# A change to a kernel

A Trainium2 kernel in raw Bass. Each change is traced through the code before it is run; then its result is given, and at the end why.

## The inputs

From the reference program:

~~~python
D_MODEL = 1024
BATCH = 1
SEQ = 256
DEPTH = 2
DEC_BATCH = 8
DEC_SEQ = 16
PAST_LEN = 128
CHUNK = 64
H_A = 4
DH_A = 64
H_B = 4
DK_B = 64
DV_B = 128
GATE_RANK = 16
GATE_TAU = 16.0
GLA_BLOCK = 64
H_C = 4
DH_C = 64
H_IDX = 4
D_IDX = 64
TOPK_MAX = 256
D_FF = 2816
SB_BLOCK = 128
DSA_BLOCK = 64
MACARON_W = 0.5
EPS = 1e-6
MIX_WIDTH = H_A * DH_A + H_B * DV_B + H_C * DH_C
IN_COLS = (H_A * DH_A, H_A * DH_A, H_A * DH_A,
           H_B * DK_B, H_B * DK_B, H_B * DV_B, H_B * DV_B, GATE_RANK,
           H_C * DH_C, DH_C, DH_C, H_IDX * D_IDX, D_IDX, H_IDX)
D_IN = sum(IN_COLS)
SPLIT_POINTS = tuple(int(v) for v in np.cumsum(IN_COLS)[:-1])
kernel_name = 'hybrid_stream_encoder_step'
_drawn_inputs = setup_inputs
def setup_inputs(seed: int = 0) -> dict:
    key = jax.random.key(seed)
    ks = jax.random.split(key, 24)
    nrm = lambda k, shape, s: jax.random.normal(k, shape, jnp.float32) * s
    return {
        'x_prompt': nrm(ks[0], (BATCH, SEQ, D_MODEL), 1.0),
        'x_sample': nrm(ks[1], (DEC_BATCH, DEC_SEQ, D_MODEL), 1.0),
        'cache_k_sb': nrm(ks[2], (DEPTH, DEC_BATCH, PAST_LEN, H_A, DH_A), 1.0),
        'cache_v_sb': nrm(ks[3], (DEPTH, DEC_BATCH, PAST_LEN, H_A, DH_A), 1.0),
        'cache_k_dsa': nrm(ks[4], (DEPTH, DEC_BATCH, PAST_LEN, DH_C), 1.0),
        'cache_v_dsa': nrm(ks[5], (DEPTH, DEC_BATCH, PAST_LEN, DH_C), 1.0),
        'cache_k_idx': nrm(ks[6], (DEPTH, DEC_BATCH, PAST_LEN, D_IDX), 1.0),
        'state_gla': nrm(ks[7], (DEPTH, DEC_BATCH, H_B, DK_B, DV_B), 0.5),
        'c_prompt': nrm(ks[8], (BATCH, D_MODEL), 1.0),
        'c_sample': nrm(ks[9], (DEC_BATCH, D_MODEL), 1.0),
        'w_ada': nrm(ks[10], (DEPTH, D_MODEL, 9 * D_MODEL), 0.5 * D_MODEL ** -0.5),
        'b_ada': nrm(ks[11], (DEPTH, 9 * D_MODEL), 0.01),
        'norm_gains': 1.0 + nrm(ks[12], (DEPTH, 6, D_MODEL), 0.05),
        'w_ffn1_in': nrm(ks[13], (DEPTH, D_MODEL, 2 * D_FF), D_MODEL ** -0.5),
        'w_ffn1_out': nrm(ks[14], (DEPTH, D_FF, D_MODEL), D_FF ** -0.5),
        'w_ffn2_in': nrm(ks[15], (DEPTH, D_MODEL, 2 * D_FF), D_MODEL ** -0.5),
        'w_ffn2_out': nrm(ks[16], (DEPTH, D_FF, D_MODEL), D_FF ** -0.5),
        'w_in': nrm(ks[17], (DEPTH, D_MODEL, D_IN), D_MODEL ** -0.5),
        'w_gla_gate': nrm(ks[18], (DEPTH, GATE_RANK, H_B * DK_B), GATE_RANK ** -0.5),
        'b_gla_gate': nrm(ks[19], (DEPTH, H_B * DK_B), 0.1),
        'gla_norm': 1.0 + nrm(ks[20], (DEPTH, H_B * DV_B), 0.05),
        'w_out': nrm(ks[21], (DEPTH, MIX_WIDTH, D_MODEL), MIX_WIDTH ** -0.5),
    }
def setup_inputs(seed=0):
    import zlib
    import numpy as np
    out = dict(_drawn_inputs(seed))
    spreads = {}
    factors = {}
    for name, (base, spread) in spreads.items():
        noise = np.random.default_rng([zlib.crc32(name.encode()), seed]).standard_normal(out[name].shape)
        drawn = base * np.exp(spread * noise) if base else spread * noise
        out[name] = __import__('jax').numpy.asarray(drawn.astype(out[name].dtype))
    for name, factor in factors.items():
        out[name] = (out[name] * factor).astype(out[name].dtype)
    return out
~~~

## The kernel

This version passes the check below. Parts that the changes do not touch are left out, as marked.

~~~python
from contextlib import ExitStack
import concourse.bass as bass
from concourse import mybir
ALU = mybir.AluOpType
ACT = mybir.ActivationFunctionType
F32 = mybir.dt.float32
F32R = mybir.dt.float32r
AX = mybir.AxisListType.X
P = 128
EPS = 1e-6
MACARON_W = 0.5
GATE_TAU = 16.0
# ... lines 13 to 18 left out
        self.sem = ctx.enter_context(nc.semaphore(name))
        self.per_layer, self.step, self.start, self.before = per_layer, step, start, before
    def credit(self, engine):
        engine.sem_inc(self.sem, self.start)
    def at(self, layer, n):
        return layer * (self.per_layer * self.step) + (n * self.step + (self.start + self.before * self.step))
def encoder_program(nc, T):
    x_prompt, x_sample = T["x_prompt"], T["x_sample"]
    _, SEQ, D = x_prompt.shape
    B, S, _ = x_sample.shape
# ... lines 29 to 40 left out
    KD = D // P
# ... lines 42 to 52 left out
    NU = 24
# ... lines 54 to 60 left out
    U_WIN = U_F1OUT + KF // 2
    U_WOUT = U_WIN + NU // 2
    U_F2IN = U_WOUT + KD // 2
# ... lines 64 to 93 left out
        earlier = [k for k in range(m) if ada_order[k] == ada_order[m]]
# ... lines 95 to 97 left out
    with ExitStack() as ctx:
# ... lines 99 to 110 left out
        act_hi = place("act_hi", [P, KD, N], F32R)
        act_lo = place("act_lo", [P, KD, N], F32R)
# ... lines 113 to 217 left out
        dsa_out = nc.alloc_sbuf_tensor_at("dsa_out", [P, 2, N], F32, offset=stage_at + 8192)
# ... lines 219 to 239 left out
        assert U_WOUT % 2 == 1
# ... lines 241 to 254 left out
        sem = lambda name: ctx.enter_context(nc.semaphore(name))
# ... lines 256 to 346 left out
        dsa_hi = sig("dsa_hi", 1)
        dsa_lo = sig("dsa_lo", 1)
        wt_tr = sig("wt_tr", 5)
        wt_ready = sig("wt_ready", 5)
        state_rows_mm = sig("state_rows_mm", 1)
# ... lines 352 to 367 left out
        q_dec_ready = sig("q_dec_ready", 1)
# ... lines 369 to 428 left out
        def _(sp):
# ... lines 430 to 450 left out
            for l in range(DEPTH):
# ... lines 452 to 496 left out
                for u, chunk in enumerate(WOUT_CHUNKS):
                    slot = (U_WOUT + u) % 2
                    slot_free(U_WOUT + u)
# ... lines 500 to 515 left out
        def _(pool):
# ... lines 517 to 560 left out
            for l in range(DEPTH):
# ... lines 562 to 610 left out
                for half in range(2):
                    pool.dma_start(kc_raw[:, :, half, :],
                                   T["cache_k_dsa"][l].rearrange("b p d -> p b d")).then_inc(k_cache_landed.sem, 16)
                    pool.dma_start(ki_raw[:, :, half, :],
                                   T["cache_k_idx"][l].rearrange("b p d -> p b d")).then_inc(k_cache_landed.sem, 16)
                pool.wait_ge(act_ready.sem, act_ready.at(l, 2 * KD))
                pass_gate()
                for half in range(2):
                    pool.dma_start(vc_past[:, :, half, :],
                                   T["cache_v_dsa"][l].rearrange("b p d -> p b d")).then_inc(v_cache_landed[0].sem, 16)
                pool.wait_ge(cum_ready.sem, cum_ready.at(l, 1))
                pool.wait_ge(z_mm.sem, z_mm.at(l, 5))
                pool.wait_ge(u_even.sem, u_even.at(l, 8))
                pool.wait_ge(u_odd.sem, u_odd.at(l, 8))
                for a, b, length in ((0, NP, LP), (NP, N, S)):
                    view = lambda t: t[:, :, a:b].rearrange("p c (n l) -> p c n l", l=length)
                    n = (b - a) // length
                    cum = view(cumdecay)
                    mid = cum[:, :, :, length // 2 - 1:length // 2].broadcast_to([P, 2, n, length])
                    end = cum[:, :, :, length - 1:length].broadcast_to([P, 2, n, length])
                    pool.tensor_tensor(view(k_in), cum, mid, ALU.subtract)
                    ins = pool.tensor_tensor(view(k_out), end, cum, ALU.subtract)
                ins.then_inc(decay_ready.sem, 1)
                q, k = U[:, QB:QB + 2, :], U[:, KB:KB + 2, :]
                pool.tensor_scalar(q, q, QSCALE, None, ALU.mult)
                pool.drain()
                pool.wait_ge(decay_exp.sem, decay_exp.at(l, 1))
                pool.tensor_tensor(k_out, k_out, k, ALU.mult).then_inc(k_out_ready.sem, 1)
                pool.tensor_tensor(k_in[:], k_in[:], k, ALU.mult)
                pool.tensor_tensor(q_in, q_in, q, ALU.mult).then_inc(qk_ready.sem, 1)
                pool.drain()
                by_step = lambda t: t.rearrange("p (g t) -> p g t", t=S)
                place_of = lambda rows, c, half, e: q_dec[rows, c, half, NP:N].rearrange("p (g e t) -> p g e t", e=2, t=S)[:, :, e, :]
                for e in (1, 0):
                    own = slice(64 * e, 64 * e + 64)
                    for half in range(2):
                        seqs = slice(NP + 64 * half, NP + 64 * half + 64)
                        pool.tensor_tensor(place_of(own, 1, half, e), by_step(q[own, 1, seqs]), by_step(decay[own, 1, seqs]), ALU.mult)
                    pool.tensor_tensor(q_dec[own, 1, e, 0:NP], q[own, 1, 0:NP], decay[own, 1, 0:NP], ALU.mult)
                pool.drain()
                for e in (1, 0):
                    own = slice(64 * e, 64 * e + 64)
                    seqs = slice(NP + 64, N)
                    pool.tensor_tensor(place_of(own, 0, 1, e), by_step(q[own, 0, seqs]), by_step(decay[own, 0, seqs]), ALU.mult)
                pool.drain()
                for g in (3, 2, 1, 0):
                    for e in (1, 0):
                        own = slice(64 * e, 64 * e + 64)
                        at, to = NP + S * g, NP + 2 * S * g + S * e
                        pool.tensor_tensor(q_dec[own, 0, 0, to:to + S], q[own, 0, at:at + S], decay[own, 0, at:at + S], ALU.mult)
                    pool.drain()
                for e in (1, 0):
                    own = slice(64 * e, 64 * e + 64)
                    pool.tensor_tensor(q_dec[own, 0, e, 0:NP], q[own, 0, 0:NP], decay[own, 0, 0:NP], ALU.mult)
                    pool.drain()
                for c, e in ((1, 1), (1, 0), (0, 1), (0, 0)):
                    other = slice(64 - 64 * e, 128 - 64 * e)
                    for half in range(2):
                        pool.memset(place_of(other, c, half, e), 0.0)
                    ins = pool.memset(q_dec[other, c, e, 0:NP], 0.0)
                ins.then_inc(q_dec_ready.sem, 1)
                pool.wait_ge(kt_tr.sem, kt_tr.at(l, 8))
                pass_gate()
                for c in range(2):
                    pool.dma_start(gstate[:, :, c, :],
                                   T["state_gla"][l, :, 2 * c:2 * c + 2].rearrange("b h k v -> (h k) b v")
                                   ).then_inc(gstate_landed.sem, 16)
                pool.wait_ge(pv_mm.sem, pv_mm.at(l, 3))
                pass_gate()
                pool.dma_start(va_past[:], T["cache_v_sb"][l].rearrange("b p h d -> p b (h d)")).then_inc(v_cache_landed[1].sem, 16)
                pool.wait_ge(tm_copied.sem, tm_copied.at(l, 6))
                pass_gate()
                for name, col, width in (("k_sb", TM_KA, 256), ("v_sb", TM_VA, 256), ("k_dsa", TM_KV, 64),
                                         ("v_dsa", TM_KV + 64, 64), ("k_idx", TM_KI, 64)):
                    dst = T[f"new_{name}_p"][l, 0]
                    dst = dst.rearrange("(t p) h d -> p t (h d)", p=P) if width == 256 else dst.rearrange("(t p) d -> p t d", p=P)
                    pool.dma_start(dst, TM[:, 0:2, col:col + width]).then_inc(rows_stored.sem, 16)
# ... lines 688 to 693 stand in the diff
                    pool.dma_start(T["new_gla_p"][l, 0, 2 * c:2 * c + 2].rearrange("h k v -> (h k) v"),
                                   states[:, NBP - 1, c, :]).then_inc(states_stored.sem, 16)
                for h in range(HB):
                    if h == 0:
                        pool.wait_ge(silu_r_ready.sem, silu_r_ready.at(l, 1))
                        pool.wait_ge(weights_ready.sem, weights_ready.at(l, 10))
                    pool.wait_ge(gla_copied.sem, gla_copied.at(l, h + 1))
                    pool.tensor_tensor(gla_out[:, h, :], gla_out[:, h, :], U[:, RB + h, :], ALU.mult).then_inc(gla_gated.sem, 1)
                pool.wait_ge(states_ready.sem, states_ready.at(l, NBP + 1))
                pass_gate()
                for c in range(2):
                    pool.dma_start(T["new_gla_s"][l, :, 2 * c:2 * c + 2].rearrange("b h k v -> (h k) b v"),
                                   gstate_new[:, :, c, :]).then_inc(states_stored.sem, 16)
                ada_load(4 * N_GAP2[l], l, GAP_OUT)
                ada_load(4 * N_GAP2[l] + 1, l, GAP_OUT)
                pool.wait_ge(gla_gated.sem, gla_gated.at(l, HB))
                pool.wait_ge(gla_mm.sem, gla_mm.at(l, HB))
                pool.wait_ge(rows_stored.sem, rows_stored.at(l, 10))
                pool.wait_ge(states_stored.sem, states_stored.at(l, 4))
                pool.wait_ge(unit_used.sem, unit_used.at(l, U_WOUT + 2))
                ada_load(4 * N_GAP2[l] + 2, l, GAP_OUT)
                ada_load(4 * N_GAP2[l] + 3, l, GAP_OUT)
                if l < LAST:
                    ada_loop(N_F2, l + 1, LOOP_F2[0], len(LOOP_F2))
                    ada_gap(N_GAP3, l + 1, GAP_F2, U_F2OUT)
            pool.wait_ge(rows_stored.sem, rows_stored.at(DEPTH, 0))
            pool.wait_ge(states_stored.sem, states_stored.at(DEPTH, 0))
        @block.scalar
        def _(act):
            u_even.credit(act)
            act.wait_ge(c_zeroed, 1)
            act.dma_start(c_rows[0:1, :], T["c_prompt"]).then_inc(c_landed, 16)
            act.dma_start(c_rows[1:NSEQ, :], T["c_sample"]).then_inc(c_landed, 16)
            act.wait_ge(c_landed, 32)
            act.activation(c_rows[:], c_rows[:], ACT.Silu).then_inc(silu_c_ready, 1)
            eps_col = small[:, 0:1]
            def sum_x(k):
                act.activation(square_out[:], x[:, TILES[k], :], ACT.Square, scale=float(D) ** -0.5, accum_out=st(k, X_SUM))
                act.drain()
                act.activation(st(k, X_STD), st(k, X_SUM), ACT.Sqrt, bias=eps_col).then_inc(x_std.sem, 1)
            def ada(n, bank=ADA_BANK, rows=ada_rows):
                act.wait_ge(ada_used, n * 4 + 4)
                act.wait_ge(ada_tr, n)
                act.activation(rows[:], ps[:, bank, 0:256], ACT.Copy).then_inc(ada_rows_ready, 1)
            def ada_pair(n):
                act.wait_ge(ada_used, 4 * n + 8)
                act.wait_ge(ada_tr, n)
                act.activation(ada_rows[:], ps[:, ADA_BANK, 0:256], ACT.Copy).then_inc(ada_rows_ready, 1)
                act.activation(ada_rows_b[:], ps[:, ADA_BANK_B, 0:256], ACT.Copy).then_inc(ada_rows_ready, 1)
            act.wait_ge(x_landed, 32)
            for k in range(TT):
                sum_x(k)
            act.wait_ge(raw_landed[0].sem, raw_landed[0].at(0, 0) + 32)
            act.activation(first_hi[:], w_raw[0][:], ACT.Copy).then_inc(hi_ready.sem, 1)
            ada(0)
            act.wait_ge(ada_used, 6)
            act.wait_ge(ada_tr, 1)
            act.activation(ada_rows[:, 0:P], ps[:, ADA_BANK, 0:P], ACT.Copy).then_inc(left_rows_ready, 1)
            for l in range(DEPTH):
                def split_hi(u, slot):
                    act.wait_ge(raw_landed[slot].sem, raw_landed[slot].at(l, 0) + (u // 2 + 1) * 32)
                    act.wait_ge(unit_used.sem, unit_used.at(l, 0) + (u - 1))
                    act.activation(w_hi[slot][:], w_raw[slot][:], ACT.Copy).then_inc(hi_ready.sem, 1)
                def split_first_hi(u, units_done):
                    act.wait_ge(raw_landed[u % 2].sem, raw_landed[u % 2].at(l, 0) + (u // 2 + 1) * 32)
                    act.wait_ge(unit_used.sem, unit_used.at(l, units_done))
                    act.activation(first_hi[:], w_raw[u % 2][:], ACT.Copy).then_inc(hi_ready.sem, 1)
                def split_hi_in_loop(j, u):
                    slot = u % 2
                    act.wait_ge(raw_landed[slot].sem, raw_landed[slot].at(l, 0) + (j * 16 + (u // 2 + 1) * 32))
                    act.wait_ge(unit_used.sem, unit_used.at(l, 0) + (j + (u - 1)))
                    act.activation(w_hi[slot][:], w_raw[slot][:], ACT.Copy).then_inc(hi_ready.sem, 1)
                def modulate(nth):
                    folded = ((FOLD_HEAD, FOLD_F2)[l], FOLD_F1[l], FOLD_GAP1[l])[nth]
                    act.wait_ge(gain_folded, folded)
                    for f in range(KD):
                        if nth == 0 and l == 0 and f == 0:
# ... lines 771 to 778 left out
                        act.activation(act_hi[:, f, 0:NP], prompt_chunk(f), ACT.Identity, scale=scale, bias=shift
# ... lines 780 to 833 left out
                def proj_out(u0, units, ahead=True):
# ... lines 835 to 837 left out
                    for u in range(u0 + (units - 1) // 2 * 2, u0 + units):
                        if ahead or u < u0 + units - 1:
                            split_hi(u + 1, (u + 1) % 2)
# ... lines 841 to 856 left out
                def w_in_unit(n, meanwhile=None):
                    split_hi(U_WIN + n + 1, (U_WIN + n + 1) % 2)
# ... lines 859 to 902 left out
                        ins = act.activation(dsa_sw[:, i, :], sample_logits(i), ACT.Exp, scale=QSCALE,
                                             bias=small[:, 16 + i:17 + i], accum_out=small[:, 32 + i:33 + i])
                    ins.then_inc(exp_ready.sem, 1)
                def decays_and_dsa_weights():
                    act.wait_ge(decay_ready.sem, decay_ready.at(l, 1))
                    act.activation(q_in, k_in[:], ACT.Exp, scale=1.0 / GATE_TAU)
                    act.activation(k_in[:], k_in[:], ACT.Exp, scale=-1.0 / GATE_TAU)
                    act.activation(k_out, k_out, ACT.Exp, scale=1.0 / GATE_TAU)
                    act.activation(decay[:], cumdecay[:], ACT.Exp, scale=1.0 / GATE_TAU).then_inc(decay_exp.sem, 1)
                    for h in range(2):
                        act.wait_ge(dsa_tr.sem, dsa_tr.at(l, h + 1))
                        act.activation(dsa_wT[:, h, :], ps[:, 4 + h, 0:N], ACT.Copy)
                    act.activation(dsa_swT[:, 0:2, :], ps[:, 4:6, N:N + P], ACT.Copy).then_inc(dsa_act_copied.sem, 1)
                def new_weights(bank, ready):
                    for i in range(PAIRS):
                        rows = slice(32 * i, 32 * i + 32)
                        ins = act.activation(snT[rows, i, :], ps[rows, bank, 0:P], ACT.Copy)
                    ins.then_inc(ready.sem, 1)
                def copy_new_and_values():
                    act.wait_ge(dsa_tr.sem, dsa_tr.at(l, HA + 1))
                    new_weights(7, new_copied)
                    act.wait_ge(pv_mm.sem, pv_mm.at(l, 2))
                    for c in range(2):
                        ins = act.activation(dsa_out[:, c, 0:NP], ps[:, DSA_PV_BANK + c, 0:NP], ACT.Copy)
                    ins.then_inc(dsa_out_copied.sem, 1)
                    copy_tm(3)
                    copy_tm(4)
                def copy_sample_values_and_rows():
                    act.wait_ge(pv_mm.sem, pv_mm.at(l, 3))
                    for h in range(2):
                        rows = slice(64 * h, 64 * h + 64)
                        ins = act.activation(dsa_out[rows, :, NP:N].rearrange("p c (b t) -> p c b t", t=S),
                                             sample_view(rows, h, DSA_SAMPLE_BANK), ACT.Copy)
                    ins.then_inc(dsa_out_copied.sem, 1)
                    act.wait_ge(krow_tr.sem, krow_tr.at(l, 1))
                    act.activation(k_rows[:, 0:2, :], ps[:, 1, :].rearrange("p (t n) -> p t n", n=256), ACT.Copy)
                    act.activation(k_rows[:, 2, :], ps[:, 7, 0:256], ACT.Identity, scale=parity[:, 0:1])
                    act.activation(k_rows[:, 3, :], ps[:, 7, 0:256], ACT.Identity, scale=parity[:, 1:2]).then_inc(krow_ready.sem, 1)
                    copy_tm(5)
                def mix_prompts(c):
                    act.wait_ge(pv_mm.sem, pv_mm.at(l, 3 + c + 1))
                    act.activation(act_hi[:, c, 0:NP], ps[:, SB_PV_BANK + c, 0:NP], ACT.Copy).then_inc(mix_hi.sem, 1)
                def mix_samples():
                    act.wait_ge(pv_mm.sem, pv_mm.at(l, 6))
                    for h in range(2):
                        rows = slice(64 * h, 64 * h + 64)
                        ins = act.activation(act_hi[rows, 0:2, NP:N].rearrange("p c (b t) -> p c b t", t=S),
                                             sample_view(rows, h, SB_SAMPLE_BANK), ACT.Copy)
                    ins.then_inc(mix_hi.sem, 1)
                def copy_tm(n):
                    g, t = n // TT, n % TT
                    act.wait_ge(tm_tr.sem, tm_tr.at(l, n + 1))
                    act.activation(TM[:, t, 512 * g:512 * g + 512], ps[:, TM_BANK[n], :], ACT.Copy).then_inc(tm_copied.sem, 1)
                def copy_first_rows():
                    copy_tm(0)
                    copy_tm(1)
                w_in_unit(0, lambda: ada_pair(N_GAP1[l]))
                w_in_unit(1, softplus)
                w_in_unit(2, copy_kvi)
                w_in_unit(3, relu_prompts)
                w_in_unit(4, copy_dsa_keys)
                w_in_unit(5, relu_samples)
                w_in_unit(6, copy_first_rows)
                w_in_unit(7, lambda: copy_tm(2))
                w_in_unit(8, exponentials)
                w_in_unit(9, decays_and_dsa_weights)
                w_in_unit(10, copy_new_and_values)
                w_in_unit(11, copy_sample_values_and_rows)
                act.drain()
                act.activation(act_hi[:, 6:8, :], dsa_out[:], ACT.Copy).then_inc(dsa_hi.sem, 1)
                for h in range(HA):
                    act.wait_ge(z_mm.sem, z_mm.at(l, 5 + h + 1))
                    act.activation(keep[:, h, :], ps[:, 4 + h, 0:N], ACT.Sigmoid, scale=-QSCALE).then_inc(keep_ready.sem, 1)
                act.wait_ge(u_odd.sem, u_odd.at(l, NU // 2))
                act.activation(U[:, RB:RB + 4, :], U[:, RB:RB + 4, :], ACT.Silu).then_inc(silu_r_ready.sem, 1)
                act.wait_ge(state_rows_mm.sem, state_rows_mm.at(l, 1))
                act.activation(state_rows, ps[:, STATE_ROW_BANK, :], ACT.Copy).then_inc(state_rows_ready.sem, 1)
# ... lines 980 to 987 stand in the diff
                def square_and_scale(h):
                    act.wait_ge(gla_mm.sem, gla_mm.at(l, h + 1))
                    prompt, sample = gla_banks(h)
                    act.activation(gla_sqs[h][:, 0:NP], prompt, ACT.Square)
                    act.activation(gla_sqs[h][:, NP:N], sample, ACT.Square).then_inc(gla_sq.sem, 1)
                    gain = params_t[:, 120 + h:121 + h]
                    act.activation(gla_out[:, h, 0:NP], prompt, ACT.Identity, scale=gain)
                    act.activation(gla_out[:, h, NP:N], sample, ACT.Identity, scale=gain).then_inc(gla_copied.sem, 1)
                copy_turned(0)
                square_and_scale(0)
                copy_turned(1)
                square_and_scale(1)
                copy_turned(2)
                square_and_scale(2)
                copy_turned(3)
                square_and_scale(3)
                mix_prompts(0)
                mix_prompts(1)
# ... lines 1006 to 1011 stand in the diff
                split_hi(U_WOUT + 2, (U_WOUT + 2) % 2)
                for h in range(HB):
                    act.wait_ge(gla_f32.sem, gla_f32.at(l, h + 1))
                    act.activation(act_hi[:, 2 + h, :], gla_out[:, h, :], ACT.Copy).then_inc(gla_hi.sem, 1)
                split_hi(U_WOUT + 3, (U_WOUT + 3) % 2)
                act.wait_ge(gla_lo.sem, gla_lo.at(l, HB))
                for n in range(2):
                    act.wait_ge(gate_tr.sem, gate_tr.at(l, 2 + n + 1))
                    if n == 0:
                        act.wait_ge(gate_spread.sem, gate_spread.at(l, 2))
                    act.activation(gate_tok[:, n, :], ps[:, 6:8, :].rearrange("p a n -> p (a n)"), ACT.Copy).then_inc(gate_read.sem, 1)
                    if n == 0:
                        split_first_hi(U_F2IN, U_WOUT + 1)
                renorm(1)
                modulate(2)
                if l < LAST:
                    four_hidden(U_F2IN, KF, 0, lambda: ada(N_GAP2[l]))
                    four_hidden(U_F2IN, KF, 4, lambda: ada(N_F2))
                    done = 8
                    hidden(U_F2IN, KF, done, 0, lambda: ada(N_F2 + 1))
                else:
                    done = 0
                    hidden(U_F2IN, KF, done, 0, lambda: ada(N_GAP2[l]))
                hidden(U_F2IN, KF, done, 1)
                with act.Fori(0, (KF - done - 2) // 2) as i:
                    for s in range(2):
                        hidden(U_F2IN, KF, i * 2 + (done + 2), s)
                proj_out(U_F2OUT, KF // 2, ahead=False)
                if l < LAST:
                    split_first_hi(UNITS, U_F2OUT + 6)
                renorm(2)
        @block.vector
        def _(dve):
            for free_slots in (lo_ready, hidden_ready, u_odd, idx_summed):
                free_slots.credit(dve)
            dve.memset(small[:], EPS)
            dve.memset(c_rows[:], 0.0).then_inc(c_zeroed, 1)
            dve.wait_ge(cT_mm, 1)
            dve.tensor_copy(silu_cT[:], ps[:, 6, 0:KD * 32].rearrange("p (f n) -> p f n", n=32)).then_inc(cT_ready, 1)
            dve.wait_ge(head_tr.sem, head_tr.at(0, 0))
            dve.tensor_copy(params_t[:, P:P + 24], ps[:, 7, 384:408]).then_inc(head_ready, 1)
            dve.drain()
            def norm_x(k):
                dve.reciprocal(st(k, X_RSTD), st(k, X_STD))
                dve.drain()
                dve.tensor_scalar(own_tok[TILES[k]], x[:, TILES[k], :], st(k, X_RSTD), None, ALU.mult).then_inc(x_normed.sem, 1)
            for k in range(TT):
                dve.wait_ge(x_std.sem, x_std.at(0, k + 1 - TT))
                norm_x(k)
            def ada(n, component, bias_at, bank=ADA_BANK_B):
                dve.wait_ge(ada_tr, n + 1)
                dst = mod[:, bass.ds(component, 1), :, :].rearrange("p a (q j) s -> p (a q) j s", j=2)
                bias = params_t[:, bass.ds(bias_at, 8)].rearrange("p (q j) -> p q j", j=2)
                for j in range(2):
                    ins = dve.tensor_tensor(dst[:, :, j, :],
                                            ps[:, bank, j * P:(j + 1) * P].rearrange("p (q s) -> p q s", q=4)[:, :, 0:NSEQ],
                                            bias[:, :, j].unsqueeze(2).broadcast_to([P, 4, NSEQ]), ALU.add)
                ins.then_inc(mod_ready, 1)
            def fold_gain(component, gain_at):
                norm, role = component // 3, component % 3
                m = mod[:, component, :, :]
                gain = params_t[:, gain_at:gain_at + KD].unsqueeze(2).broadcast_to([P, KD, NSEQ])
                if role == 1:
                    return dve.scalar_tensor_tensor(out=m, in0=m, scalar=1.0, in1=gain, op0=ALU.add, op1=ALU.mult)
                return dve.scalar_tensor_tensor(out=m, in0=m, scalar=1.0 if norm == 1 else MACARON_W, in1=gain,
                                                op0=ALU.mult, op1=ALU.mult)
            samples_4d = lambda t: t.rearrange("p (f b t) -> p f b t", f=KD, t=S)
            def scale_samples(nth):
                dve.wait_ge(sample_tr.sem, sample_tr.at(0, nth))
                dve.tensor_tensor(samples_4d(own_tok[2]), samples_4d(ps[:, 4:6, :].rearrange("p a n -> p (a n)")),
                                  per_seq(3 * (nth % 3) + 1), ALU.mult)
                dve.drain()
            dve.wait_ge(hi_ready.sem, hi_ready.at(0, 1))
            dve.tensor_tensor(first_lo[:], w_raw[0][:], first_hi[:].bitcast(F32), ALU.subtract).then_inc(lo_ready.sem, 1)
            ada(0, 1, P + 8)
            dve.drain()
# ... lines 1088 to 1098 left out
            for l in range(DEPTH):
                def split_lo(g, slot):
                    dve.wait_ge(hi_ready.sem, hi_ready.at(l, 1) + g)
                    dve.tensor_tensor(w_lo[slot][:], w_raw[slot][:], w_hi[slot][:].bitcast(F32), ALU.subtract).then_inc(lo_ready.sem, 1)
                def split_first_lo(u):
                    dve.wait_ge(hi_ready.sem, hi_ready.at(l, u + 1))
                    dve.tensor_tensor(first_lo[:], w_raw[u % 2][:], first_hi[:].bitcast(F32), ALU.subtract).then_inc(lo_ready.sem, 1)
                def split_prompt(nth, f):
                    dve.wait_ge(y_ready.sem, y_ready.at(l, nth * KD + f + 1))
                    dve.tensor_tensor(act_lo[:, f, 0:NP], y[:, f, :], act_hi[:, f, 0:NP].bitcast(F32),
                                      ALU.subtract).then_inc(act_ready.sem, 1)
# ... lines 1110 to 1120 left out
                def high_half(a):
                    dve.tensor_copy(act_hi[:, half_of(a), NP:N], half_tok(a).rearrange("p (f n) -> p f n", f=KD // 2)
                                    ).then_inc(sample_hi.sem, 1)
                    dve.drain()
                def low_half(a):
                    dve.tensor_tensor(act_lo[:, half_of(a), NP:N], half_tok(a).rearrange("p (f n) -> p f n", f=KD // 2),
                                      act_hi[:, half_of(a), NP:N].bitcast(F32), ALU.subtract)
# ... lines 1128 to 1219 left out
                def hidden(u0, h0, j, s):
# ... lines 1221 to 1228 left out
                    dve.tensor_tensor(hid_lo[:, chunk, :], one, hid_hi[:, chunk, :].bitcast(F32), ALU.subtract).then_inc(hidden_ready.sem, 1)
# ... lines 1230 to 1312 left out
                def mix_low_prompts(c):
                    dve.wait_ge(mix_hi.sem, mix_hi.at(l, c + 1))
                    dve.tensor_tensor(act_lo[:, c, 0:NP], ps[:, SB_PV_BANK + c, 0:NP], act_hi[:, c, 0:NP].bitcast(F32),
                                      ALU.subtract).then_inc(mix_lo.sem, 1)
                def mix_low_samples():
                    dve.wait_ge(mix_hi.sem, mix_hi.at(l, 3))
                    for h in range(2):
                        rows = slice(64 * h, 64 * h + 64)
                        v = lambda t: t[rows, 0:2, NP:N].rearrange("p c (b t) -> p c b t", t=S)
                        ins = dve.tensor_tensor(v(act_lo), sample_view(rows, h, SB_SAMPLE_BANK), v(act_hi).bitcast(F32), ALU.subtract)
# ... lines 1323 to 1328 left out
                def sum_decays():
                    dve.wait_ge(softplus_ready.sem, softplus_ready.at(l, 1))
                    for c in range(2):
                        dve.tensor_tensor(gate_low[c], gate_low[c], cumdecay[:, c, :], ALU.subtract)
# ... lines 1333 to 1428 left out
                    copy_sb_keys(2)
                    copy_sb_keys(3)
                    dve.wait_ge(dsa_tr.sem, dsa_tr.at(l, HA))
                    dve.tensor_copy(dsa_wT[:, 2:4, :], ps[:, 6:8, 0:N])
                    dve.tensor_copy(dsa_swT[:, 2:4, :], ps[:, 6:8, N:N + P]).then_inc(dsa_dve_copied.sem, 1)
                def spread_sb_queries():
                    dve.wait_ge(u_even.sem, u_even.at(l, 4))
                    for c in range(2):
                        dve.memset(qa_bd[c], 0.0)
                    dve.drain()
                    block_diagonal(qa_bd, QA).then_inc(bd_ready.sem, 1)
                w_in_unit(0)
                add_gap1()
                w_in_unit(1, split_gate)
                w_in_unit(2, sum_decays)
                spread_queries()
                w_in_unit(3, sum_index)
                prompt_rounds(0)
                w_in_unit(4, lambda: prompt_rounds(1, 2, 3))
                prompt_rounds(4)
                w_in_unit(5, select_own_weights)
                read_sample_scores()
                prompt_rounds(7)
                w_in_unit(6, lambda: sample_rounds(0, 1, 2, 3))
                sample_rounds(4)
                dve.tensor_scalar(off[:], left[:], TAKEN_BELOW, LOGIT_OFF, ALU.is_gt, ALU.mult).then_inc(off_ready.sem, 1)
                dve.drain()
                w_in_unit(7, prompt_logits)
                w_in_unit(8, prompt_weights)
                sample_weights()
                w_in_unit(9, copy_dsa_weights)
                w_in_unit(10, spread_sb_queries)
                w_in_unit(11)
                att_v = att[:].rearrange("p t (c e n) -> p t c e n", c=2, e=2)
                for kind in range(2):
                    dve.wait_ge(att_mm.sem, att_mm.at(l, kind + 1))
                    for e in range(2):
                        for t in ((0, 1), (2,))[kind]:
                            ins = dve.tensor_tensor(att_v[:, t, :, e, :],
                                                    ps[:, 4 + 2 * kind + e, t % 2 * 256:t % 2 * 256 + 256].rearrange("p (c n) -> p c n", n=P),
                                                    gla_mask[:, kind, :].unsqueeze(1).broadcast_to([P, 2, P]), ALU.mult)
                    ins.then_inc(att_ready.sem, 1)
                dve.wait_ge(kv_mm.sem, kv_mm.at(l, 1))
                for n in range(NBP):
                    for c in range(2):
                        kv = ps[:, n % 4, (n // 4 * 2 + c) * P:(n // 4 * 2 + c + 1) * P]
                        if n == 0:
                            ins = dve.tensor_copy(states[:, 0, c, :], kv)
                        else:
                            end = LP * n + LP - 1
                            ins = dve.scalar_tensor_tensor(out=states[:, n, c, :], in0=states[:, n - 1, c, :],
                                                           scalar=decay[:, c, end:end + 1], in1=kv, op0=ALU.mult, op1=ALU.add)
                    ins.then_inc(states_ready.sem, 1)
                    dve.drain()
                dve.memset(rest[:, :, P:P + 1], 1.0)
                dve.memset(rest[:, :, N + 1:N + 2], 1.0)
                dve.memset(rest_s[:, :, NK:NK + 1], 1.0)
                for h in range(HA):
                    dve.wait_ge(keep_ready.sem, keep_ready.at(l, h + 1))
                    for a in (0, 2 * P):
                        dve.tensor_tensor(keep[:, h, a:a + P], keep[:, h, a:a + P], causal[:], ALU.max)
                    dve.drain()
                    for a, b, at in ((0, P, 0), (P, N, P + 1)):
                        dve.tensor_tensor_scan(rest[:, h, at:at + b - a][:, ::-1], keep[:, h, a:b][:, ::-1], ones_row[:, 0:b - a],
                                               1.0, ALU.mult, ALU.mult)
                    dve.drain()
                    for a, b, at in ((0, P, 0), (P, N, P + 1)):
                        ins = dve.tensor_tensor(keep[:, h, a:b], rest[:, h, at + 1:at + 1 + b - a], rest[:, h, at:at + b - a], ALU.subtract)
                    ins.then_inc(weights_ready.sem, 1)
                dve.wait_ge(keep_ready.sem, keep_ready.at(l, 5))
                dve.tensor_tensor(keep_s[:, :, PAST:NK], keep_s[:, :, PAST:NK], sb_mask[:].unsqueeze(1).broadcast_to([P, PAIRS, 32]), ALU.max)
                dve.drain()
                for i in range(PAIRS):
                    dve.tensor_tensor_scan(rest_s[:, i, 0:NK][:, ::-1], keep_s[:, i, :][:, ::-1], ones_row[:, 0:NK], 1.0, ALU.mult, ALU.mult)
                dve.drain()
                dve.tensor_tensor(keep_s[:], rest_s[:, :, 1:NK + 1], rest_s[:, :, 0:NK], ALU.subtract).then_inc(weights_ready.sem, 1)
                def gla_low(h):
# ... lines 1506 to 1513 stand in the diff
                dve.wait_ge(kv_mm.sem, kv_mm.at(l, 2))
                for b in range(B):
                    for c in range(2):
                        end = NP + S * b + S - 1
                        ins = dve.scalar_tensor_tensor(out=gstate_new[:, b, c, :], in0=gstate[:, b, c, :],
                                                       scalar=decay[:, c, end:end + 1],
                                                       in1=ps[:, 4 + b // 2, (b % 2 * 2 + c) * P:(b % 2 * 2 + c + 1) * P],
                                                       op0=ALU.mult, op1=ALU.add)
                ins.then_inc(states_ready.sem, 1)
                dve.wait_ge(sample_rows_mm.sem, sample_rows_mm.at(l, 1))
                dve.tensor_copy(sample_rows, ps[:, 0, :]).then_inc(sample_rows_ready.sem, 1)
                mix_low_samples()
                dve.wait_ge(gla_mean_mm.sem, gla_mean_mm.at(l, 1))
                split_lo(U_WOUT + 1, (U_WOUT + 1) % 2)
                dve.wait_ge(gla_std.sem, gla_std.at(l, 1))
                dve.reciprocal(last_std[:], last_std[:]).then_inc(gla_inverse.sem, 1)
                for h in range(HB):
                    if h == 2:
                        split_lo(U_WOUT + 2, (U_WOUT + 2) % 2)
                    dve.wait_ge(gla_gated.sem, gla_gated.at(l, h + 1))
                    dve.wait_ge(gla_spread.sem, gla_spread.at(l, h + 1))
                    dve.tensor_tensor(gla_out[:, h, :], gla_out[:, h, :], ps[:, 6 + h % 2, 0:N], ALU.mult).then_inc(gla_f32.sem, 1)
                    if h >= 1:
                        gla_low(h - 1)
                gla_low(HB - 1)
                dve.wait_ge(rows_stored.sem, rows_stored.at(l, 10))
                dve.wait_ge(states_stored.sem, states_stored.at(l, 4))
                spread_gate(1)
                split_lo(U_WOUT + 3, (U_WOUT + 3) % 2)
                split_first_lo(U_F2IN)
                dve.wait_ge(gate_read.sem, gate_read.at(l, 4))
                renorm(1)
                split_by_halves(2)
                if l < LAST:
                    def after_first():
                        read_head()
                        add_gap2()
                    four_hidden(U_F2IN, KF, 0, after_first)
                    four_hidden(U_F2IN, KF, 4, lambda: ada(N_F2, 0, P))
                    done = 8
                    hidden(U_F2IN, KF, done, 0)
                    ada(N_F2 + 1, 1, P + 8)
                    dve.drain()
                    fold_gain(1, P + 16).then_inc(gain_folded, 1)
                else:
                    done = 0
                    hidden(U_F2IN, KF, done, 0)
                    add_gap2()
                hidden(U_F2IN, KF, done, 1)
                with dve.Fori(0, (KF - done - 2) // 2) as i:
                    for s in range(2):
                        hidden(U_F2IN, KF, i * 2 + (done + 2), s)
                proj_out(U_F2OUT, KF // 2, 2)
                if l < LAST:
                    split_first_lo(UNITS)
                renorm(2)
        @block.tensor
        def _(pe):
            for never_zero in (unit_used, params_tr, kt_tr, gate_mm):
                never_zero.credit(pe)
            pe.wait_ge(ident_ready, 1)
            pe.wait_ge(silu_c_ready, 1)
            for f in range(KD):
                m = pe.transpose(ps[:, 6, 32 * f:32 * f + 32], c_rows[:, f * P:(f + 1) * P], ident[0:32, 0:32])
            m.then_inc(cT_mm, 1)
            pe.wait_ge(head_landed.sem, head_landed.at(0, 0))
            pe.matmul(ps[:, 7, 384:408], head, ident[0:24, 0:24], start=True, stop=True).then_inc(head_tr.sem, 1)
            def transpose_samples(banks=SAMPLE_BANKS, chunks=range(KD)):
                for f in chunks:
                    m = pe.transpose(ps[:, banks[f // 4], (f % 4) * P:(f % 4 + 1) * P], own_tok[2][:, f * P:(f + 1) * P], ident[:])
                return m
            def transpose_prompts(t, chunks):
                for f in chunks:
                    m = pe.transpose(prompt_chunk(f)[:, t * P:(t + 1) * P], own_tok[t][:, f * P:(f + 1) * P], ident[:])
                return m
            for k, tile in enumerate(TILES):
                pe.wait_ge(x_normed.sem, x_normed.at(0, k + 1 - TT))
# ... lines 1591 to 1645 left out
            for l in range(DEPTH):
# ... lines 1647 to 1652 left out
                def high_products_ahead(bank, hi, lo, nth, between):
                    for f in range(KD):
                        if between is not None:
                            between(f)
                        a, al = act_hi[:, f, :], act_lo[:, f, :]
# ... lines 1658 to 1668 left out
                def low_weights_behind(bank, hi, lo, nth, lo_split):
                    for f in range(KD):
                        pe.wait_ge(act_ready.sem, act_ready.at(l, nth * KD + f + 1))
                        for half, at in enumerate((0, 1024)):
                            w = hi[:, at + f * P:at + f * P + P]
                            pe.matmul(ps[:, bank + half, 0:N], w, act_hi[:, f, :], start=(f == 0), stop=False)
                            pe.matmul(ps[:, bank + half, 0:N], w, act_lo[:, f, :], start=False, stop=False)
                    lo_split()
                    for f in range(KD):
                        for half, at in enumerate((0, 1024)):
                            m = pe.matmul(ps[:, bank + half, 0:N], lo[:, at + f * P:at + f * P + P], act_hi[:, f, :],
                                          start=False, stop=(f == KD - 1))
                    return m
                def column_tiles(bank, hi, lo, ats, stride, nth, midway=None, between=None):
                    for f in range(KD):
# ... lines 1684 to 1688 left out
                        for half, at in enumerate(ats):
                            cols = slice(at + f * stride, at + f * stride + P)
                            m = three_products(ps[:, bank + half, 0:N], hi[:, cols], lo[:, cols],
                                               act_hi[:, f, :], act_lo[:, f, :], f == 0, f == KD - 1)
# ... lines 1693 to 2064 left out
                m.then_inc(state_rows_mm.sem, 1)
# ... lines 2066 to 2130 left out
                def dsa_part(tile):
                    for kc in range(2):
                        m = tile_products(U_WOUT % 2, tile, act_hi, act_lo, WOUT_CHUNKS[0] + kc, kc, kc == 0, False)
                    return m
                split_ready(U_WOUT)
                pe.wait_ge(dsa_lo.sem, dsa_lo.at(l, 1))
# ... lines 2137 to 2145 left out
                split_ready(U_WOUT + 1)
                for kc in range(2):
                    for tile in TILES:
                        m = tile_products((U_WOUT + 1) % 2, tile, act_hi, act_lo, WOUT_CHUNKS[1] + kc, kc, False, False)
# ... lines 2150 to 2160 left out
                last_two(U_WOUT + 2, WOUT_CHUNKS[2:4], act_hi, act_lo, 1, gla_ready, lambda: gates_to_tokens(1, 1))
# ... lines 2162 to 2203 left out
~~~

## The check

Each version is built for the chip and then run in the instruction-level simulator with its race detector on. The run must end, and the outputs must be finite and agree with the reference within bounds. A version can fail by a data race, a semaphore race, a deadlock, NaN or inf, wrong values, a read of memory that it has not written, or a refusal by the build. The simulator fills memory that was never written with NaN and refuses most reads of bytes that still belong to an earlier tile.

## Change 1, to the kernel above

~~~diff
--- before.py
+++ after.py
@@ -688,6 +688,10 @@
                     dst = T[f"new_{name}_s"][l]
                     dst = dst.rearrange("b s h d -> (b s) (h d)") if width == 256 else dst.rearrange("b s d -> (b s) d")
                     pool.dma_start(dst, TM[:, 2, col:col + width]).then_inc(rows_stored.sem, 16)
+                pool.drain()
+                pool.wait_ge(dsa_hi.sem, dsa_hi.at(l, 1))
+                pool.tensor_tensor(act_lo[:, 6:8, :], dsa_out[:], act_hi[:, 6:8, :].bitcast(F32), ALU.subtract).then_inc(dsa_lo.sem, 1)
+                pool.drain()
                 pool.wait_ge(states_ready.sem, states_ready.at(l, NBP))
                 pass_gate()
                 for c in range(2):
@@ -980,8 +984,6 @@
                 act.wait_ge(z_mm.sem, z_mm.at(l, 10))
                 act.activation(keep_s[:, 0:3, :], ps[:, 0, 0:3 * NK].rearrange("p (i k) -> p i k", k=NK), ACT.Sigmoid, scale=-QSCALE)
                 act.activation(keep_s[:, 3, :], ps[:, 1, 0:NK], ACT.Sigmoid, scale=-QSCALE).then_inc(keep_ready.sem, 1)
-                act.wait_ge(state_rows_mm.sem, state_rows_mm.at(l, 1))
-                split_hi(U_WOUT + 1, (U_WOUT + 1) % 2)
                 def copy_turned(h):
                     act.wait_ge(wt_tr.sem, wt_tr.at(l, h + 1))
                     act.activation(sb_wT[:, h, :], ps[:, SB_TURN_BANK[h], 0:N], ACT.Copy).then_inc(wt_ready.sem, 1)
@@ -1006,6 +1008,8 @@
                 act.wait_ge(wt_tr.sem, wt_tr.at(l, 5))
                 act.activation(sb_swT[:], ps[:, 0, :].rearrange("p (i r) -> p i r", r=P), ACT.Copy).then_inc(past_turned.sem, 1)
                 new_weights(1, wt_ready)
+                act.wait_ge(state_rows_mm.sem, state_rows_mm.at(l, 1))
+                split_hi(U_WOUT + 1, (U_WOUT + 1) % 2)
                 mix_samples()
                 act.wait_ge(gla_mean_mm.sem, gla_mean_mm.at(l, 1))
                 act.activation(last_std[:], ps[:, GLA_STD_BANK, 0:N], ACT.Sqrt, bias=eps_col).then_inc(gla_std.sem, 1)
@@ -1506,8 +1510,6 @@
                     dve.wait_ge(gla_hi.sem, gla_hi.at(l, h + 1))
                     dve.tensor_tensor(act_lo[:, 2 + h, :], gla_out[:, h, :], act_hi[:, 2 + h, :].bitcast(F32),
                                       ALU.subtract).then_inc(gla_lo.sem, 1)
-                dve.wait_ge(dsa_hi.sem, dsa_hi.at(l, 1))
-                dve.tensor_tensor(act_lo[:, 6:8, :], dsa_out[:], act_hi[:, 6:8, :].bitcast(F32), ALU.subtract).then_inc(dsa_lo.sem, 1)
                 mix_low_prompts(0)
                 mix_low_prompts(1)
                 dve.drain()
~~~

### Trace

1. Hunks in order.
   - Pool, after the `rows_stored` DMAs: a drain, a wait on `dsa_hi`, a subtract into `act_lo[:, 6:8, :]` from `dsa_out` and `act_hi[:, 6:8, :]`, an increment of `dsa_lo`, and a drain.
   - Scalar, before `copy_turned`: the second `state_rows_mm` wait and `split_hi(U_WOUT + 1)` leave.
   - Scalar, after `new_weights(1, wt_ready)`: both lines return, touching `w_raw[0]`, `w_hi[0]` and `hi_ready`.
   - Vector, before `mix_low_prompts(0)`: the `dsa_hi` wait and the same subtract leave.

2. Is the new Pool instruction legal? `dsa_out` is allocated with `alloc_sbuf_tensor_at`. `act_hi` and `act_lo` come from `place` as [P, KD, N] F32R, and transfers of SBUF tensors use the same helper family. No `ps` operand appears, so the Trainium skill's PSUM page, which bars GpSimd from PSUM, is respected. All three operands are [128, 2, 384], since N = 256 + 128. The subtract is a kind Pool already runs on `k_in`. Legal on the printed lines.

3. Does Pool read finished data? Scalar writes `dsa_out[:, c, 0:NP]` in unit 10 and the sample part in unit 11. It then runs `act.drain()`, copies to `act_hi[:, 6:8, :]` and attaches `.then_inc(dsa_hi.sem, 1)` to that copy. With one increment per layer, layer 0 waits for the first and layer 1 for the second. Both inputs are complete, and the completion increment orders them against Pool.

4. Does Pool overwrite `act_lo[:, 6:8, :]` while the w_in matmuls still read it? `dsa_hi` follows Scalar's overwrite of `act_hi[:, 6:8, :]`, which the same matmuls read, so Scalar must already be behind unit 11. Its wait inside `w_in_unit` is in left-out lines 859 onward. The moved subtract used this same `dsa_hi` wait, but Vector also had its own `w_in_unit(11)` behind it. Pool has instead passed `pv_mm` 3 and `tm_copied` 6. Matmuls complete in program order, and the group ends with the f = 7 products. A Scalar wait that protects the last `act_hi` read therefore protects the `act_lo` reads too. The exact line is unseen, and nothing printed contradicts it.

5. Can the new Pool wait close a cycle? Pool already waited `tm_copied.at(l, 6)`, from `copy_tm(5)` in Scalar's unit 11. After that Scalar needs the rest of its unit 11, a drain and the copy to raise `dsa_hi`. No new Pool result stands between the two. The later Pool work (`states_ready` NBP, `gla_gated`) is only delayed by the `dsa_hi` wait, one subtract and two drains.

6. Is `dsa_lo` still counted correctly? It is one per layer, now raised only by Pool. PE waits `dsa_lo.at(l, 1)` before `dsa_part`. Layer 1's Pool increment comes after the layer-0 `unit_used.at(l, U_WOUT + 2)` wait, so PE has already passed the layer-0 wait. No increment is confused with another.

7. Did PE rely on `dsa_lo` to know Vector's progress? The old increment came after Vector's `att_ready`, `states_ready` and fifth `weights_ready`, and before `mix_low_prompts`. It never covered the `gstate_new` reads of banks 4 to 7 or the mix reads. The earlier Vector reads carry their own semaphores. PE's waits around 2066 to 2145 are left out, so the bank handover for `dsa_part` cannot be fully read.

8. Does Vector lose an order? `mix_low_prompts(0)` waits `mix_hi` 1, and Scalar raises it after `dsa_hi`. It writes chunks 0 and 1, `gla_low` writes 2 to 5, and Pool writes 6 and 7. These are disjoint. Later reuse of `dsa_out` bytes by Pool's `ada_load` follows Pool's drain. Whether any Vector tensor lies over `dsa_out` is in left-out lines.

9. Can the later `split_hi(U_WOUT + 1)` deadlock? It now follows `wt_tr` 1 to 5, `gla_mm` 1 to 4 and `pv_mm` 4 and 5. PE's `split_ready(U_WOUT + 1)` precedes the `WOUT_CHUNKS[1]` products, after `dsa_part`. Vector's `split_lo(U_WOUT + 1)` already stands after `mix_low_samples`, which needs `mix_hi` 3 from Scalar's `mix_samples`, later still than the new place. Any consumer of the low split was thus already behind all these waits. SP's reload of slot 0 for `U_WOUT + 3` needs that low split as well.

10. Do counts or slots shift? U_WOUT is odd, so U_WOUT + 1 uses slot 0. The order of `hi_ready` stays U_WOUT, U_WOUT + 1, U_WOUT + 2, because the next split follows `mix_samples`. The `unit_used` threshold is unchanged and satisfied. `state_rows_mm` was already waited for `state_rows`, so its move changes nothing.

11. Weighing: no printed line leads to a fault. The riskiest access is Pool's write of `act_lo[:, 6:8, :]`, closed by `pool.wait_ge(dsa_hi.sem, dsa_hi.at(l, 1))`. The remaining doubt is a hidden PSUM or overlay order that the Vector increment carried. A pass is expected.

Verdict before the run: it passes the check (chance of passing: 81 in 100).

### Result

The version passed the check. It also gave the right result on a Trainium2 chip.

## Why change 1 passed

A near version failed with a data race:

~~~text
RaceCondition: Serialization hazard (Pool instruction with Q7 core 0 writing SBUF partitions 64-79 then Pool instruction with Q7 core 4 writing SBUF partitions 64-79): the earlier instruction is Pool instruction #139 and engine Pool is only synchronized with Pool instructions through #127 when the current instruction issues; two Q7 cores both reading, or both writing, the same 16 SBUF partitions at the same time can corrupt data and hang the Pool engine (seen on trn2 hardware). Make the Pool engine wait for the earlier instruction's completion before it issues the current one.
Earlier instruction:
[cut]
~~~

From that version to this one:

~~~diff
--- before.py
+++ after.py
@@ -689,6 +689,8 @@
                     dst = dst.rearrange("b s h d -> (b s) (h d)") if width == 256 else dst.rearrange("b s d -> (b s) d")
                     pool.dma_start(dst, TM[:, 2, col:col + width]).then_inc(rows_stored.sem, 16)
+                pool.drain()
                 pool.wait_ge(dsa_hi.sem, dsa_hi.at(l, 1))
                 pool.tensor_tensor(act_lo[:, 6:8, :], dsa_out[:], act_hi[:, 6:8, :].bitcast(F32), ALU.subtract).then_inc(dsa_lo.sem, 1)
+                pool.drain()
                 pool.wait_ge(states_ready.sem, states_ready.at(l, NBP))
                 pass_gate()
~~~

The riskiest place is the subtract's new neighbour on Pool. The last printed Pool compute before it is the memset for `c, e = 0, 0`, whose `other` is `slice(64, 128)`. Counted from start partition 64, Q7 core 0 writes partitions 64-79. The subtract covers all 128 partitions from 0, so core 4 writes 64-79. The near version's message names exactly these cores and partitions. Its #139 is likely one of those memsets, since the message does not name the statement.

That version already had `pool.wait_ge(dsa_hi.sem, dsa_hi.at(l, 1))`. The wait orders Scalar's data but left Pool synchronized only through #127. The passing version adds `pool.drain()` in front. By the Trainium skill's PSUM page a drain waits until the engine is fully idle, and its GPSIMD page says consecutive Pool instructions are no barrier between cores. The rule on two cores sharing 16 partitions comes from the message.

In the kernel before the change, the next Pool compute was the `gla_out` multiply, behind `gla_copied`. That wait likely came after the memsets through `q_dec_ready` and PE, whose lines are left out. The second drain stands between two computes that both start at partition 0. No run shows whether it is needed (not run).

The trace in hindsight. The outcome was right, but the trace never tested the risk that decides it. Step 11 is false: the riskiest access is "closed by `pool.wait_ge(dsa_hi.sem, dsa_hi.at(l, 1))`", yet the near version had that wait and raced. The closing line is the `pool.drain()` before it. Steps 3, 5 and 6 correctly order the inputs, rule out a cycle and count `dsa_lo`. Steps 4, 7, 8 and 9 rested partly on left-out lines: the wait in `w_in_unit`, PE's bank handover, the tensors over `dsa_out`, and `split_ready`. The simulator pass settles those doubts for the simulator. The chip run adds a right result.

To carry over. When a full-partition compute is moved onto Pool, compare its start partition with the preceding Pool computes'.
